# Attention: order of the row-sum matmuls, the row-sum copy-out and the output combination within a chunk step, on the tensor, scalar and vector engines

A Trainium2 kernel in raw Bass, reviewed for correctness before it was run.

## The reference

~~~python
import jax, jax.numpy as jnp
from jax import lax
import numpy as np
D_MODEL = 1024
BATCH = 1
SEQ = 2048
DEPTH = 2
DEC_BATCH = 1
DEC_SEQ = 512
PAST_LEN = 128
N_MIXERS = 2
EPS = 1e-6
N_MEM = 256
MEM_HEADS = 4
MEM_HDIM = 64
MEM_WIDTH = MEM_HEADS * MEM_HDIM
MLA_HEADS = 12
QK_NOPE = 64
QK_ROPE = 32
QK_HEAD = QK_NOPE + QK_ROPE
V_HEAD = 64
Q_LORA = 384
KV_LORA = 256
MLA_WIDTH = MLA_HEADS * V_HEAD
ROPE_BASE = 10000.0
Q_BLOCK = 128
CHUNK = 128
SG_GROUPS = 8
SG_WIDTH = 768
SG_GDIM = SG_WIDTH // SG_GROUPS
BRANCH = MLA_WIDTH + MEM_WIDTH
IN_A = Q_LORA + KV_LORA + QK_ROPE + MEM_WIDTH + BRANCH
IN_B = 2 * SG_WIDTH + MEM_WIDTH + BRANCH
N_A = (DEPTH + 1) // 2
N_B = DEPTH // 2
kernel_name = 'hybrid_mla_sgu_memory_encoder'
def rmsnorm(x, g):
    xf = x.astype(jnp.float32)
    y = xf * lax.rsqrt(jnp.mean(xf * xf, axis=-1, keepdims=True) + EPS)
    return (y * g.astype(jnp.float32)).astype(x.dtype)
def rope_tables(seq):
    inv = 1.0 / (ROPE_BASE ** (jnp.arange(0, QK_ROPE, 2, dtype=jnp.float32) / QK_ROPE))
    ang = jnp.arange(seq, dtype=jnp.float32)[:, None] * inv[None, :]
    return jnp.cos(ang), jnp.sin(ang)
def apply_rope(x, cos, sin):
    x1, x2 = jnp.split(x, 2, axis=-1)
    c = cos[None, :, None, :]
    s = sin[None, :, None, :]
    return jnp.concatenate([x1 * c - x2 * s, x1 * s + x2 * c], axis=-1).astype(x.dtype)
def block_attention(q, k, v, scale):
    B, S, H, Dk = q.shape
    Dv = v.shape[-1]
    nb = S // Q_BLOCK
    qb = q.reshape(B, nb, Q_BLOCK, H, Dk).transpose(1, 0, 2, 3, 4)
    def one_block(qblk):
        s = jnp.einsum('bqhd,bkhd->bhqk', qblk, k, preferred_element_type=jnp.float32) * scale
        p = jax.nn.softmax(s, axis=-1)
        return jnp.einsum('bhqk,bkhd->bqhd', p.astype(v.dtype), v)
    o = lax.map(one_block, qb)
    return o.transpose(1, 0, 2, 3, 4).reshape(B, S, H * Dv)
def mla_mixer(q_lat, kv_lat, k_pe, cos, sin, qlat_g, kvlat_g, w_uq, w_ukv, q_norm_g, k_norm_g):
    B, S, _ = q_lat.shape
    q = (rmsnorm(q_lat, qlat_g) @ w_uq).reshape(B, S, MLA_HEADS, QK_HEAD)
    q = rmsnorm(q, q_norm_g)
    q = jnp.concatenate([q[..., :QK_NOPE], apply_rope(q[..., QK_NOPE:], cos, sin)], axis=-1)
    kv = (rmsnorm(kv_lat, kvlat_g) @ w_ukv).reshape(B, S, MLA_HEADS, QK_NOPE + V_HEAD)
    k_nope, v = kv[..., :QK_NOPE], kv[..., QK_NOPE:]
    k_pe_h = jnp.broadcast_to(k_pe[:, :, None, :], (B, S, MLA_HEADS, QK_ROPE))
    k = rmsnorm(jnp.concatenate([k_nope, k_pe_h], axis=-1), k_norm_g)
    k = jnp.concatenate([k[..., :QK_NOPE], apply_rope(k[..., QK_NOPE:], cos, sin)], axis=-1)
    return block_attention(q, k, v, QK_HEAD ** -0.5)
def sgu_mixer(uv, v_norm_g, w_s, b_s):
    B, S, _ = uv.shape
    uv = jax.nn.gelu(uv)
    u, v = uv[..., :SG_WIDTH], uv[..., SG_WIDTH:]
    v = rmsnorm(v, v_norm_g)
    vc = v.reshape(B, S // CHUNK, CHUNK, SG_GROUPS, SG_GDIM)
    mixed = jnp.einsum('gts,bcsgd->bctgd', w_s, vc) + b_s.T[None, None, :, :, None]
    return u * mixed.reshape(B, S, SG_WIDTH)
def memory_attention(q_mem, mem, mem_g, w_mem_kv, mq_g, mk_g):
    B, S, _ = q_mem.shape
    q = rmsnorm(q_mem.reshape(B, S, MEM_HEADS, MEM_HDIM), mq_g)
    kv = rmsnorm(mem, mem_g) @ w_mem_kv
    k = rmsnorm(kv[..., :MEM_WIDTH].reshape(B, N_MEM, MEM_HEADS, MEM_HDIM), mk_g)
    v = kv[..., MEM_WIDTH:].reshape(B, N_MEM, MEM_HEADS, MEM_HDIM)
    s = jnp.einsum('bqhd,bkhd->bhqk', q, k, preferred_element_type=jnp.float32) * (MEM_HDIM ** -0.5)
    p = jax.nn.softmax(s, axis=-1)
    o = jnp.einsum('bhqk,bkhd->bqhd', p.astype(v.dtype), v)
    return o.reshape(B, S, MEM_WIDTH)
def encoder_trunk(x, mem, ln_g, w_in_a, a_qlat_g, a_kvlat_g, a_w_uq, a_w_ukv, a_q_norm_g, a_k_norm_g,
                  w_in_b, b_v_norm_g, b_w_s, b_bias, mem_norm_g, w_mem_kv, mem_q_norm_g, mem_k_norm_g, w_out):
    S = x.shape[1]
    cos, sin = rope_tables(S)
    for i in range(DEPTH):
        h = rmsnorm(x, ln_g[i])
        j = i // N_MIXERS
        if i % N_MIXERS == 0:
            p = h @ w_in_a[j]
            q_lat, kv_lat, k_pe, q_mem, gate = jnp.split(
                p, [Q_LORA, Q_LORA + KV_LORA, Q_LORA + KV_LORA + QK_ROPE,
                    Q_LORA + KV_LORA + QK_ROPE + MEM_WIDTH], axis=-1)
            o_mix = mla_mixer(q_lat, kv_lat, k_pe, cos, sin, a_qlat_g[j], a_kvlat_g[j], a_w_uq[j],
                              a_w_ukv[j], a_q_norm_g[j], a_k_norm_g[j])
        else:
            p = h @ w_in_b[j]
            uv, q_mem, gate = jnp.split(p, [2 * SG_WIDTH, 2 * SG_WIDTH + MEM_WIDTH], axis=-1)
            o_mix = sgu_mixer(uv, b_v_norm_g[j], b_w_s[j], b_bias[j])
        o_mem = memory_attention(q_mem, mem, mem_norm_g[i], w_mem_kv[i], mem_q_norm_g[i], mem_k_norm_g[i])
        o = jnp.concatenate([o_mix, o_mem], axis=-1) * jax.nn.silu(gate)
        x = x + o @ w_out[i]
    return x
def setup_inputs(seed: int = 0) -> dict:
    key = jax.random.key(seed)
    ks = jax.random.split(key, 22)
    f = jnp.float32
    def nrm(k, shape, scale):
        return jax.random.normal(k, shape, f) * scale
    def gain(k, shape):
        return 1.0 + 0.02 * jax.random.normal(k, shape, f)
    return {
        'x_prompt': nrm(ks[0], (BATCH, SEQ, D_MODEL), 1.0),
        'x_sample': nrm(ks[1], (DEC_BATCH, DEC_SEQ, D_MODEL), 1.0),
        'mem_prompt': nrm(ks[2], (BATCH, N_MEM, D_MODEL), 1.0),
        'mem_sample': nrm(ks[3], (DEC_BATCH, N_MEM, D_MODEL), 1.0),
        'ln_g': gain(ks[4], (DEPTH, D_MODEL)),
        'w_in_a': nrm(ks[5], (N_A, D_MODEL, IN_A), D_MODEL ** -0.5),
        'a_qlat_g': gain(ks[6], (N_A, Q_LORA)),
        'a_kvlat_g': gain(ks[7], (N_A, KV_LORA)),
        'a_w_uq': nrm(ks[8], (N_A, Q_LORA, MLA_HEADS * QK_HEAD), Q_LORA ** -0.5),
        'a_w_ukv': nrm(ks[9], (N_A, KV_LORA, MLA_HEADS * (QK_NOPE + V_HEAD)), KV_LORA ** -0.5),
        'a_q_norm_g': gain(ks[10], (N_A, QK_HEAD)),
        'a_k_norm_g': gain(ks[11], (N_A, QK_HEAD)),
        'w_in_b': nrm(ks[12], (N_B, D_MODEL, IN_B), D_MODEL ** -0.5),
        'b_v_norm_g': gain(ks[13], (N_B, SG_WIDTH)),
        'b_w_s': nrm(ks[14], (N_B, SG_GROUPS, CHUNK, CHUNK), CHUNK ** -0.5),
        'b_bias': 1.0 + 0.1 * jax.random.normal(ks[15], (N_B, SG_GROUPS, CHUNK), f),
        'mem_norm_g': gain(ks[16], (DEPTH, D_MODEL)),
        'w_mem_kv': nrm(ks[17], (DEPTH, D_MODEL, 2 * MEM_WIDTH), D_MODEL ** -0.5),
        'mem_q_norm_g': gain(ks[18], (DEPTH, MEM_HDIM)),
        'mem_k_norm_g': gain(ks[19], (DEPTH, MEM_HDIM)),
        'w_out': nrm(ks[20], (DEPTH, BRANCH, D_MODEL), BRANCH ** -0.5),
    }
def reference(x_prompt, x_sample, mem_prompt, mem_sample, ln_g, w_in_a, a_qlat_g, a_kvlat_g, a_w_uq,
              a_w_ukv, a_q_norm_g, a_k_norm_g, w_in_b, b_v_norm_g, b_w_s, b_bias, mem_norm_g, w_mem_kv,
              mem_q_norm_g, mem_k_norm_g, w_out):
    y_prompt = encoder_trunk(x_prompt, mem_prompt, ln_g, w_in_a, a_qlat_g, a_kvlat_g, a_w_uq, a_w_ukv,
                             a_q_norm_g, a_k_norm_g, w_in_b, b_v_norm_g, b_w_s, b_bias, mem_norm_g,
                             w_mem_kv, mem_q_norm_g, mem_k_norm_g, w_out)
    y_sample = encoder_trunk(x_sample, mem_sample, ln_g, w_in_a, a_qlat_g, a_kvlat_g, a_w_uq, a_w_ukv,
                             a_q_norm_g, a_k_norm_g, w_in_b, b_v_norm_g, b_w_s, b_bias, mem_norm_g,
                             w_mem_kv, mem_q_norm_g, mem_k_norm_g, w_out)
    return (y_prompt, y_sample)
_drawn_inputs = setup_inputs
def setup_inputs(seed=0):
    import zlib
    import numpy as np
    out = dict(_drawn_inputs(seed))
    spreads = {}
    factors = {'ln_g': 4.082,
     'a_qlat_g': 8.0,
     'a_kvlat_g': 8.0,
     'a_q_norm_g': 8.0,
     'a_k_norm_g': 8.0,
     'b_v_norm_g': 8.0,
     'mem_norm_g': 8.0,
     'mem_q_norm_g': 8.0,
     'mem_k_norm_g': 8.0}
    for name, (base, spread) in spreads.items():
        noise = np.random.default_rng([zlib.crc32(name.encode()), seed]).standard_normal(out[name].shape)
        drawn = base * np.exp(spread * noise) if base else spread * noise
        out[name] = __import__('jax').numpy.asarray(drawn.astype(out[name].dtype))
    for name, factor in factors.items():
        out[name] = (out[name] * factor).astype(out[name].dtype)
    return out
~~~

## The kernel before

This version passed the check below.

Parts that the change does not touch are left out, as marked.

~~~python
from contextlib import ExitStack
import numpy as np
import concourse.bass as bass
from concourse import mybir
ALU = mybir.AluOpType
ACT = mybir.ActivationFunctionType
AX = mybir.AxisListType
F32 = mybir.dt.float32
F32R = mybir.dt.float32r
P = 128
D = 1024
KD = D // P
PROMPT, SAMPLE, MEM = 2048, 512, 256
TOK = PROMPT + SAMPLE
TILES = TOK // P
PT_TILES = PROMPT // P
MEM_TILES = 2 * MEM // P
EPS = 1e-6
QL, KVL, RP, NOPE, VH, NH = 384, 256, 32, 64, 64, 12
QK = NOPE + RP
LATK = (QL + KVL) // P
MH, MHD = 4, 64
MW = MH * MHD
MIX = 768
SGG, SGD = 8, 96
BLK = 512
def f32(ap):
    return ap.bitcast(F32)
def run_pairs(eng, pairs, step):
    for u in range(2):
        step(0, u, True, False)
    with eng.Fori(1, pairs - 1) as j:
        for u in range(2):
            step(j, u, False, False)
    for u in range(2):
        step(pairs - 1, u, False, True)
class Space:
    def __init__(self, nc, name):
# ... lines 39 to 46 left out
    def sb(self, name, shape, dt=F32):
        return self.ctx.enter_context(self.nc.sbuf_tensor(f"{self.name}_{name}", shape, dt))
    def ps(self, name, shape):
        return self.ctx.enter_context(self.nc.psum_tensor(f"{self.name}_{name}", shape, F32))
    def sem(self, name):
        self.sems.append(self.nc.alloc_semaphore(f"{self.name}_{name}"))
# ... lines 53 to 105 left out
class NormTranspose:
    N = TILES + MEM_TILES
# ... lines 108 to 188 left out
def latents(nc, K, A, rows_of, hT, latT, kpe_all):
    QW, KW = QL, KVL + RP
# ... lines 191 to 339 left out
def heads(nc, K, A, latT, kpe_all, qT, kT, vS):
    G, HPG = 3, 4
    with Space(nc, "hd") as s:
# ... lines 343 to 373 left out
        MADE = 13
        NP = TILES // 2
        with nc.Block() as block:
# ... lines 377 to 504 left out
            def _(pool):
                def step(j, u, first, last):
# ... lines 507 to 512 left out
                    H = RP // 2
# ... lines 514 to 528 left out
            def _(dve):
                w.take_lo(dve)
                dve.wait_ge(tabs, 16 * 7)
                H = RP // 2
# ... lines 533 to 591 left out
class Chunk:
    PROMPTS, LAST = NH * PROMPT // BLK, NH * (PROMPT + SAMPLE) // BLK - 1
    def __init__(self, j, k):
# ... lines 595 to 599 left out
        self.sample = m >= 0
        self.pairs = 2 if self.sample else 8
        self.pieces = 4 if self.sample else 16
        p = self.PROMPTS
# ... lines 604 to 621 left out
def run_chunks(eng, step):
# ... lines 623 to 627 left out
    for n in range(Chunk.PROMPTS - 8, Chunk.LAST + 1):
        step(Chunk(0, n))
def max_pieces(c, t):
    if c.pairs == 2:
        ahead, pieces = c.ahead(2), (2 * t, 2 * t + 1)
    elif t < 5:
# ... lines 634 to 637 left out
def attention(nc, K, qT, kT, vS, omix, sums_out):
    SCALE = float(QK) ** -0.5
    with Space(nc, "at") as s:
# ... lines 641 to 659 left out
        o_ps = s.ps("o", [P, BLK])
        mxp = [s.ps(f"mxp{u}", [P, BLK]) for u in range(2)]
        misc = s.ps("misc", [P, BLK])
        (const_in, k_load, v_load, k_hi, k_lo, v_hi, v_lo, q_hi, q_lo, scored, p_in, p_hi, p_lo, summed,
         valued, mx_mm, mx_in, m4_in, neg_in, shift_mm, shifted, d_mm, d_in, up_in, o_in) = (s.sem(n) for n in (
             "const", "k_load", "v_load", "k_hi", "k_lo", "v_hi", "v_lo", "q_hi", "q_lo", "scored", "p_in",
             "p_hi", "p_lo", "summed", "valued", "mx_mm", "mx_in", "m4", "neg", "shift_mm", "shifted",
             "d_mm", "d_in", "up_in", "o_in"))
        q_load = [s.sem(f"q_load{u}") for u in range(2)]
        o_out = [s.sem(f"o_out{u}") for u in range(2)]
        SLOTS = NH + NH * SAMPLE // PROMPT
        def v_loaded(load):
            return load * 16 + 16 if not isinstance(load, int) or load < NH else NH * 16 + (load - NH + 1) * 64
        with nc.Block() as block:
            @block.sync
            def _(sp):
                def load_q(c):
                    after(sp, q_lo, c.n - 1)
                    if c.sample:
                        src = qT[c.n - c.PROMPTS, :, PROMPT:TOK]
                    else:
                        src = qT[bass.ds(c.load, 1), :, c.part * BLK:(c.part + 1) * BLK].rearrange(
                            "o d t -> (o d) t")
                    sp.dma_start(qraw[:, c.slot, :], src).then_inc(q_load[c.slot], 16)
                def load_k(load):
                    after(sp, k_lo, load * 4)
                    if isinstance(load, int) and load >= NH:
                        h0 = (load - NH) * 4
                        sp.dma_start(kraw[:].rearrange("d (h t) -> d h t", h=4),
                                     kT[h0:h0 + 4, :, PROMPT:TOK].rearrange("h d t -> d h t")
                                     ).then_inc(k_load, 16)
                    else:
                        sp.dma_start(kraw[:], kT[bass.ds(load, 1), :, 0:PROMPT].rearrange(
                            "o d t -> (o d) t")).then_inc(k_load, 16)
                def load_v(load):
                    after(sp, v_lo, load)
                    if isinstance(load, int) and load >= NH:
                        for n in range(4):
                            h = (load - NH) * 4 + n
                            sp.dma_start(vraw[:, 4 * n:4 * n + 4, :], vS[PROMPT:TOK, h * VH:(h + 1) * VH]
                                         .rearrange("(t p) n -> p t n", p=P)).then_inc(v_load, 16)
                    else:
                        sp.dma_start(vraw[:], vS[0:PROMPT, bass.ds(load * VH, VH)].rearrange(
                            "(t p) n -> p t n", p=P)).then_inc(v_load, 16)
                def store(c):
                    sp.wait_ge(o_in, c.n + 1)
                    if c.sample:
                        h = c.n - c.PROMPTS
                        dst = omix[h * VH:(h + 1) * VH, PROMPT:TOK]
                    else:
                        dst = omix[bass.ds(c.load * VH, VH), c.part * BLK:(c.part + 1) * BLK]
                    sp.dma_start(dst, ost[:, c.slot, :]).then_inc(o_out[c.slot], 16)
                    sp.wait_ge(d_in, c.n + 1)
                    if c.sample:
                        dst = sums_out[h:h + 1, PROMPT:TOK]
                    else:
                        dst = sums_out[bass.ds(c.load, 1), c.part * BLK:(c.part + 1) * BLK]
                    sp.dma_start(dst, drow[:, c.slot, :]).then_inc(o_out[c.slot], 16)
                load_q(Chunk(0, 0))
                load_k(0)
                load_v(0)
                load_q(Chunk(0, 1))
                load_q(Chunk(0, 2))
                load_q(Chunk(0, 3))
                load_k(1)
                load_v(1)
                def step(c):
                    if c.ahead(4).exists():
                        load_q(c.ahead(4))
                    more = not c.known or c.load + 2 < SLOTS
                    if c.part == 2 and more:
                        load_k(c.load + 2)
                    if c.part == 3 and more:
                        load_v(c.load + 2)
                    if not c.known or c.n > 0:
                        store(before(c, 1))
                run_chunks(sp, step)
                store(Chunk(0, Chunk.LAST))
                for u in range(2):
                    sp.wait_ge(o_out[u], 32 * (Chunk.LAST + 1) // 2)
            @block.tensor
            def _(pe):
                def scores(c, t):
                    if t == 0:
                        pe.wait_ge(shifted, c.n + 1)
                        pe.wait_ge(q_lo, c.n + 1)
                        pe.wait_ge(k_lo, c.load * 4 + 4)
                    g = (c.g0_mod + t) % 2
                    after(pe, p_hi, c.g0 + (t - 1))
                    for b in range(2):
                        ks = slice((c.tile0 + 2 * t + b) * P, (c.tile0 + 2 * t + b + 1) * P)
                        pe.matmul(sc[g][:, b, :], khi[:, c.kv, ks], qhi[:, c.quad, :], start=True,
                                  stop=False)
                        pe.matmul(sc[g][:, b, :], khi[:, c.kv, ks], qlo[:, c.quad, :], start=False,
                                  stop=False)
                        m = pe.matmul(sc[g][:, b, :], klo[:, c.kv, ks], qhi[0:QK, c.quad, :],
                                      start=False, stop=True)
                    m.then_inc(scored, 1)
                def maximum(c, pieces):
                    for n in pieces:
                        if n == 0:
                            pe.wait_ge(q_hi, c.n + 1)
                            pe.wait_ge(k_hi, c.load * 4 + 4)
                        after(pe, mx_in, c.mx0 + (n - 1))
                        qt, kb = (n, c.part) if c.sample else (n // 4, n % 4)
                        pe.matmul(mxp[n % 2][:], qhi[0:QK, c.quad, qt * P:(qt + 1) * P],
                                  khi[0:QK, c.kv, kb * BLK:(kb + 1) * BLK], start=True,
                                  stop=True).then_inc(mx_mm, 1)
                def shift(c):
                    pe.wait_ge(neg_in, c.n + 1)
                    after(pe, d_in, c.n - 1)
                    for qt in range(4):
                        m = pe.matmul(misc[0:1, qt * P:(qt + 1) * P], neg[:, qt:qt + 1], K.identr[:],
                                      start=True, stop=True)
                    m.then_inc(shift_mm, 1)
                def value(c, t):
                    if t == 0:
                        pe.wait_ge(v_lo, c.load + 1)
                        after(pe, o_in, c.n)
                    g = (c.g0_mod + t) % 2
                    pe.wait_ge(p_lo, c.g0 + (t + 1))
                    for b in range(2):
                        vt = v[:, c.kv, c.tile0 + 2 * t + b].rearrange("p a n -> p (a n)")
                        pe.matmul(o_ps[:], vt, ph[:, g, b, :], start=t == 0 and b == 0, stop=False)
                        m = pe.matmul(o_ps[:], vt, pl[:, g, b, :], start=False,
                                      stop=t == c.pairs - 1 and b == 1)
                    m.then_inc(valued, 1)
                def sums(c):
                    pe.wait_ge(summed, c.sum0 + (c.pairs - 1))
                    pe.wait_ge(shifted, c.n + 2 if c.ahead(1).exists() else c.n + 1)
                    for half in range(2):
                        m = pe.matmul(misc[0:1, :], K.ones[:, 0:1],
                                      acc[:, c.slot, half * BLK:(half + 1) * BLK], start=half == 0,
                                      stop=half == 1)
                    m.then_inc(d_mm, 1)
                pe.wait_ge(const_in, 2)
                c0 = Chunk(0, 0)
                maximum(c0, range(c0.pieces))
                shift(c0)
                scores(c0, 0)
                maximum(c0.ahead(1), range(6))
                def step(c):
                    nxt, prev = c.ahead(1), before(c, 1)
                    has_prev = not c.known or c.n > 0
                    for t in range(c.pairs):
                        if t < c.pairs - 1:
                            scores(c, t + 1)
                        maximum(*max_pieces(c, t))
                        if nxt.exists() and t == c.pairs - 1:
                            scores(nxt, 0)
                        if t > 0:
                            value(c, t - 1)
                        elif has_prev:
                            value(prev, prev.pairs - 1)
                        if has_prev and t == (1 if c.pairs == 8 else 0):
                            sums(prev)
                        if nxt.exists() and t == (5 if c.pairs == 8 else 0):
                            shift(nxt)
                run_chunks(pe, step)
                last = Chunk(0, Chunk.LAST)
                value(last, last.pairs - 1)
                sums(last)
            def split_work(c):
                if c.known and c.load + 1 >= SLOTS:
                    return []
                work = {0: [("k", 0), ("k", 1)], 1: [("k", 2), ("k", 3)], 2: [("v", 0)], 3: []}[c.part]
                at = [2, 4] if c.pairs == 8 else [1, 1]
                return [(at[n], *x) for n, x in enumerate(work)]
            @block.scalar
            def _(act):
                def hi_q(c):
                    act.wait_ge(q_load[c.slot], c.half * 16 + 16)
                    if not c.known or c.n >= 4:
                        act.wait_ge(scored, before(c, 3).g0)
                    act.copy(qhi[0:QK, c.quad, :], qraw[:, c.slot, :]).then_inc(q_hi, 1)
                def hi_k(load, kv, part, free_at):
                    act.wait_ge(k_load, load * 16 + 16)
                    after(act, scored, free_at)
                    ks = slice(part * BLK, (part + 1) * BLK)
                    act.copy(khi[0:QK, kv, ks], kraw[:, ks]).then_inc(k_hi, 1)
                def hi_v(load, kv, free_at):
                    act.wait_ge(v_load, v_loaded(load))
                    after(act, valued, free_at)
                    act.copy(v[:, kv, :, 0, :], vraw[:]).then_inc(v_hi, 1)
                def row(c):
                    act.wait_ge(shift_mm, c.n + 1)
                    act.copy(qhi[QK:QK + 1, c.quad, :], misc[0:1, :]).then_inc(shifted, 1)
                def exps(c, t):
                    g = (c.g0_mod + t) % 4
                    act.wait_ge(scored, c.g0 + (t + 1))
                    if not c.known or c.n > 0 or t >= 4:
                        if t >= 4:
                            act.wait_ge(summed, c.sum0 + max(t - 4, 1))
                        elif c.pairs == 2 or t < 4:
                            act.wait_ge(summed, c.sum0)
                    after(act, p_lo, c.g0 + (t - 1))
                    act.activation(pf[:, g, :], sc[g % 2][:].rearrange("p b n -> p (b n)"), ACT.Exp,
                                   scale=SCALE).then_inc(p_in, 1)
                    after(act, valued, c.g0 + (t - 1))
                    act.activation(ph[:, g % 2], sc[g % 2][:], ACT.Exp, scale=SCALE).then_inc(p_hi, 1)
                def upper(c):
                    act.wait_ge(valued, c.g0 + c.pairs)
                    after(act, o_in, c.n)
                    act.copy(up[:], o_ps[VH:2 * VH, :]).then_inc(up_in, 1)
                def sum_row(c):
                    act.wait_ge(d_mm, c.n + 1)
                    if not c.known or c.n >= 2:
                        act.wait_ge(o_out[c.slot], c.half * 32)
                    act.copy(drow[:, c.slot, :], misc[0:1, :]).then_inc(d_in, 1)
                c0 = Chunk(0, 0)
                hi_q(c0)
                for part in range(4):
                    hi_k(0, 0, part, 0)
                hi_q(c0.ahead(1))
                hi_v(0, 0, 0)
                row(c0)
                def step(c):
                    nxt, prev = c.ahead(1), before(c, 1)
                    has_prev = not c.known or c.n > 0
                    if c.ahead(2).exists():
                        hi_q(c.ahead(2))
                    for t in range(c.pairs):
                        exps(c, t)
                        if has_prev and t == (1 if c.pairs == 8 else 0):
                            upper(prev)
                        if has_prev and t == (2 if c.pairs == 8 else 0):
                            sum_row(prev)
                        if nxt.exists() and t == (6 if c.pairs == 8 else 0):
                            row(nxt)
                        for at, what, part in split_work(c):
                            if at == t and what == "k":
                                hi_k(c.load + 1, 1 - c.kv, part, Chunk(c.j, c.k - c.part).g0)
                            elif at == t:
                                hi_v(c.load + 1, 1 - c.kv, Chunk(c.j, c.k - c.part).g0)
                run_chunks(act, step)
                upper(Chunk(0, Chunk.LAST))
                sum_row(Chunk(0, Chunk.LAST))
            @block.gpsimd
            def _(pool):
                def lo_q(c):
                    pool.wait_ge(q_hi, c.n + 1)
                    pool.tensor_tensor(qlo[0:QK, c.quad, :], qraw[:, c.slot, :],
                                       f32(qhi[0:QK, c.quad, :]), ALU.subtract).then_inc(q_lo, 1)
                def lo_k(load, kv, part):
                    pool.wait_ge(k_hi, load * 4 + (part + 1))
                    ks = slice(part * BLK, (part + 1) * BLK)
                    pool.tensor_tensor(klo[:, kv, ks], kraw[:, ks], f32(khi[0:QK, kv, ks]),
                                       ALU.subtract).then_inc(k_lo, 1)
                def lo_v(load, kv):
                    pool.wait_ge(v_hi, load + 1)
                    pool.tensor_tensor(v[:, kv, :, 1, :], vraw[:], f32(v[:, kv, :, 0, :]),
                                       ALU.subtract).then_inc(v_lo, 1)
                lo_q(Chunk(0, 0))
                for part in range(4):
                    lo_k(0, 0, part)
                lo_q(Chunk(0, 1))
                lo_v(0, 0)
                def step(c):
                    if c.ahead(2).exists():
                        lo_q(c.ahead(2))
                    for t in range(c.pairs):
                        g = (c.g0_mod + t) % 4
                        if t > 0:
                            pool.wait_ge(p_in, c.g0 + (t + 1))
                            if t == 1:
                                after(pool, d_mm, c.n - 1)
                            else:
                                pool.wait_ge(summed, c.sum0 + (t - 1))
                            pool.tensor_tensor(acc[:, c.slot, :],
                                               pf[:, (g - 1) % 4, :] if t == 1 else acc[:, c.slot, :],
                                               pf[:, g, :], ALU.add).then_inc(summed, 1)
                        for at, what, part in split_work(c):
                            if at == t and what == "k":
                                lo_k(c.load + 1, 1 - c.kv, part)
                            elif at == t:
                                lo_v(c.load + 1, 1 - c.kv)
                run_chunks(pool, step)
            @block.vector
            def _(dve):
                def maxima(c, pieces):
                    for n in pieces:
                        dve.wait_ge(mx_mm, c.mx0 + (n + 1))
                        dve.tensor_reduce(mx[:, n:n + 1], mxp[n % 2][:], AX.X, ALU.max).then_inc(mx_in, 1)
                    if len(pieces) and pieces[-1] == c.pieces - 1:
                        dve.wait_ge(mx_in, c.mx0 + c.pieces)
                        dve.tensor_reduce(m4[:], mx[:, 0:c.pieces].rearrange("p (q n) -> p q n", q=4),
                                          AX.X, ALU.max).then_inc(m4_in, 1)
                        dve.wait_ge(m4_in, c.n + 1)
                        after(dve, shift_mm, c.n)
                        dve.tensor_scalar(neg[:], m4[:], -1.0, None, ALU.mult).then_inc(neg_in, 1)
                def low(c, t):
                    g = (c.g0_mod + t) % 4
                    dve.wait_ge(p_hi, c.g0 + (t + 1))
                    after(dve, valued, c.g0 + (t - 1))
                    dve.tensor_tensor(pl[:, g % 2].rearrange("p b n -> p (b n)"), pf[:, g, :],
                                      f32(ph[:, g % 2]).rearrange("p b n -> p (b n)"),
                                      ALU.subtract).then_inc(p_lo, 1)
                def halves(c):
                    dve.wait_ge(up_in, c.n + 1)
                    if not c.known or c.n >= 2:
                        dve.wait_ge(o_out[c.slot], c.half * 32)
                    dve.tensor_tensor(ost[:, c.slot, :], o_ps[0:VH, :], up[:], ALU.add).then_inc(o_in, 1)
                dve.memset(f32(khi[QK:QK + 1, :, :]), 1.0).then_inc(const_in, 1)
                dve.memset(f32(qlo[QK:QK + 1, :, :]), 0.0).then_inc(const_in, 1)
                maxima(Chunk(0, 0), range(16))
                maxima(Chunk(0, 1), range(6))
                def step(c):
                    for t in range(c.pairs):
                        low(c, t)
                        maxima(*max_pieces(c, t))
                        if (not c.known or c.n > 0) and t == (1 if c.pairs == 8 else 0):
                            halves(before(c, 1))
                run_chunks(dve, step)
                last = Chunk(0, Chunk.LAST)
                halves(last)
class MemoryRows:
    def __init__(self, s):
        self.k_hi = s.sb("mk_hi", [P, 2, 2, 2, MEM], F32R)
        self.k_lo = s.sb("mk_lo", [P, 2, 2, 2, MEM], F32R)
        self.v = s.sb("mv", [P, 2, 2, MH, 2, MHD], F32R)
def memory_keys(nc, K, w_kv, g_k, hT, M, name):
    with Space(nc, name) as s:
        w = Weights(s, 8, [("kv", [w_kv[k * P:(k + 1) * P, :] for k in range(KD)], 2 * MW)])
        h = s.sb("h", [P, 2, 2, D], F32R)
        g = s.sb("g", [P, 1])
        sq = s.sb("sq", [P, MW])
        mean = s.sb("mean", [P, MH])
        rstd = s.sb("rstd", [P, MH])
        kn = s.sb("kn", [P, MW])
        acc = [s.ps(f"acc{u}", [P, 2 * MW]) for u in range(2)]
        pt = s.ps("pt", [P, 2, P])
        g_in, mm, squared, red, mean_in, rstd_in, v_hi, v_lo, normed, turned, k_hi, k_lo, zeroed = (
            s.sem(n) for n in ("g", "mm", "squared", "red", "mean_in", "rstd_in", "v_hi", "v_lo", "normed",
                               "turned", "k_hi", "k_lo", "zeroed"))
        h_in = [s.sem(f"h{u}") for u in range(2)]
        with nc.Block() as block:
            @block.sync
            def _(sp):
                sp.dma_start(g[:], g_k).then_inc(g_in, 16)
                w.load(sp)
                for i in range(MEM_TILES):
                    if i >= 2:
                        sp.wait_ge(mm, i - 1)
                    sp.dma_start(f32(h[:, i % 2]), hT[TILES + i]).then_inc(h_in[i % 2], 16)
            @block.tensor
            def _(pe):
                def kv(i):
                    pe.wait_ge(h_in[i % 2], 16 * (i // 2 + 1))
                    if i >= 2:
                        pe.wait_ge(v_lo, i - 1)
                        pe.wait_ge(normed, i - 1)
                    for k in range(KD):
                        if i == 0:
                            w.ready(pe, "kv", k)
                        m = product(pe, acc[i % 2][:], h[:, i % 2, 0, k * P:(k + 1) * P],
                                    h[:, i % 2, 1, k * P:(k + 1) * P], w.hi["kv"][:, k],
                                    w.lo["kv"][:, k], k == 0, k == KD - 1)
                    m.then_inc(mm, 1)
                kv(0)
                for i in range(MEM_TILES):
                    if i + 1 < MEM_TILES:
                        kv(i + 1)
                    pe.wait_ge(normed, i + 1)
                    if i >= 1:
                        pe.wait_ge(k_lo, 4 * i)
                    for n in range(2):
                        m = pe.transpose(pt[:, n, :], kn[:, n * P:(n + 1) * P], K.ident[:])
                    m.then_inc(turned, 1)
            @block.gpsimd
            def _(pool):
                pool.memset(f32(M.k_hi[:]), 0.0).then_inc(zeroed, 1)
                pool.memset(f32(M.k_lo[:]), 0.0).then_inc(zeroed, 1)
                for i in range(MEM_TILES):
                    pool.wait_ge(mean_in, i + 1)
                    pool.tensor_tensor(rstd[:], mean[:], K.mhalf[:, 0:MH], ALU.pow).then_inc(rstd_in, 1)
            @block.scalar
            def _(act):
                w.round_hi(act)
                act.wait_ge(g_in, 16)
                act.wait_ge(zeroed, 2)
                for i in range(MEM_TILES):
                    a = acc[i % 2]
                    act.wait_ge(mm, i + 1)
                    if i >= 1:
                        act.wait_ge(red, i)
                    act.activation(sq[:], a[:, 0:MW], ACT.Square, scale=float(MHD) ** -0.5
                                   ).then_inc(squared, 1)
                    act.copy(M.v[:, i // 2, i % 2, :, 0, :],
                             a[:, MW:].rearrange("p (h n) -> p h n", h=MH)).then_inc(v_hi, 1)
                    act.wait_ge(turned, i + 1)
                    for n in range(2):
                        for e in range(2):
                            act.activation(
                                M.k_hi[e * MHD:(e + 1) * MHD, i // 2, n, e, (i % 2) * P:(i % 2 + 1) * P],
                                pt[e * MHD:(e + 1) * MHD, n, :], ACT.Copy,
                                scale=g[e * MHD:(e + 1) * MHD, 0:1]).then_inc(k_hi, 1)
            @block.vector
            def _(dve):
                w.take_lo(dve)
                dve.wait_ge(g_in, 16)
                dve.wait_ge(zeroed, 2)
                for i in range(MEM_TILES):
                    a = acc[i % 2]
                    dve.wait_ge(v_hi, i + 1)
                    dve.tensor_tensor(M.v[:, i // 2, i % 2, :, 1, :],
                                      a[:, MW:].rearrange("p (h n) -> p h n", h=MH),
                                      f32(M.v[:, i // 2, i % 2, :, 0, :]), ALU.subtract).then_inc(v_lo, 1)
                    dve.tensor_reduce(mean[:], sq[:].rearrange("p (h n) -> p h n", h=MH), AX.X,
                                      ALU.add).then_inc(red, 1)
                    dve.wait_ge(red, i + 1)
                    dve.tensor_scalar(mean[:], mean[:], EPS, 1.0, ALU.add, ALU.mult).then_inc(mean_in, 1)
                    dve.wait_ge(rstd_in, i + 1)
                    if i >= 1:
                        dve.wait_ge(turned, i)
                    dve.tensor_tensor(kn[:].rearrange("p (h n) -> p h n", h=MH),
                                      a[:, 0:MW].rearrange("p (h n) -> p h n", h=MH),
                                      rstd[:].rearrange("p (h o) -> p h o", o=1).broadcast_to(
                                          [P, MH, MHD]), ALU.mult).then_inc(normed, 1)
                    dve.wait_ge(k_hi, 4 * i + 4)
                    for n in range(2):
                        for e in range(2):
                            ps = slice(e * MHD, (e + 1) * MHD)
                            cs = slice((i % 2) * P, (i % 2 + 1) * P)
                            dve.scalar_tensor_tensor(
                                M.k_lo[ps, i // 2, n, e, cs], pt[ps, n, :], g[ps, 0:1],
                                f32(M.k_hi[ps, i // 2, n, e, cs]), ALU.mult,
                                ALU.subtract).then_inc(k_lo, 1)
                dve.wait_ge(k_lo, 4 * MEM_TILES)
def tile_back(j, u, back):
    i = j * 2 + (u - back)
    return i, (u - back) % 2, not isinstance(i, int) or 0 <= i < TILES
def memory_attention(nc, K, w_q, g_q, hT, M, omix, name):
    SC = float(MHD) ** -0.5
    with Space(nc, name) as s:
        w = Weights(s, 8, [("q", [w_q[k * P:(k + 1) * P, :] for k in range(KD)], MW)])
        h = s.sb("h", [P, 2, 2, D], F32R)
        g = s.sb("g", [P, 1])
        sq = s.sb("sq", [P, MW])
        mean = s.sb("mean", [P, MH])
        rstd = s.sb("rstd", [P, MH])
        qn = s.sb("qn", [P, MW])
        q_hi = s.sb("qT_hi", [P, 2, P], F32R)
        q_lo = s.sb("qT_lo", [P, 2, P], F32R)
        top = s.sb("top", [P, MH])
        ntop = s.sb("ntop", [P, MH])
        total = s.sb("total", [P, MH])
        inv = s.sb("inv", [P, MH])
        e = s.sb("e", [P, MH, MEM])
        pn = s.sb("pn", [P, 2, MH, MEM])
        p_hi = s.sb("p_hi", [P, MH * 2, P], F32R)
        p_lo = s.sb("p_lo", [P, MH * 2, P], F32R)
        up = s.sb("up", [MHD, MH * P])
        ost = s.sb("ost", [MHD, 2, MH * P])
        q_ps = s.ps("q", [P, MW])
        t_ps = s.ps("t", [P, 2, P])
        s_ps = s.ps("s", [P, MH, MEM])
        p_ps = s.ps("p", [P, MH * 2, P])
        o_ps = s.ps("o", [P, MH * P])
        (g_in, mm, squared, red, mean_in, rstd_in, normed, turned, qh, ql, scored, top_in, ntop_in, exps,
         inv_in, pn_in, p_turned, ph, plo, valued, up_in, o_in) = (s.sem(n) for n in (
             "g_in", "mm", "squared", "red", "mean_in", "rstd_in", "normed", "turned", "qh", "ql", "scored",
             "top_in", "ntop_in", "exps", "inv_in", "pn_in", "p_turned", "ph", "plo", "valued", "up_in",
             "o_in"))
# ... lines 1123 to 1291 left out
def gating(nc, K, w_g, hT, omix, ogT, name, sums=None, inv_s=None):
    FT, NB = D // P, TOK // BLK
    with Space(nc, name) as s:
# ... lines 1295 to 1310 left out
        N = NB * FT
        def divided(n):
            return sums is not None and n % FT < MIX // P
        arrived, count = [], [0, 0, 0]
        for n in range(N):
            count[n % 3] += 48 if divided(n) else 16
            arrived.append(count[n % 3])
        with nc.Block() as block:
            @block.sync
            def _(sp):
# ... lines 1321 to 1328 left out
                def load_o(n):
# ... lines 1330 to 1334 left out
                    if divided(n):
                        for e in range(2):
                            sp.dma_start(r[e * VH:(e + 1) * VH, n % 3, :],
                                         inv_s[2 * f + e:2 * f + e + 1, ts].broadcast_to([VH, BLK])
                                         ).then_inc(o_in[n % 3], 16)
                if sums is not None:
                    flat = sums.rearrange("h t -> (h t)").rearrange("(p n) -> p n", p=P)
                    sp.dma_start(rows[:], flat).then_inc(rows_in, 16)
                for k in range(KD):
# ... lines 1344 to 1348 left out
                load_h(1)
                if sums is not None:
                    sp.wait_ge(inv_in, 1)
                    sp.dma_start(inv_s.rearrange("h t -> (h t)").rearrange("(p n) -> p n", p=P),
# ... lines 1353 to 1403 left out
            def _(dve):
                w.take_lo(dve)
                if sums is not None:
                    dve.wait_ge(rows_in, 16)
                    dve.reciprocal(rows[:], rows[:]).then_inc(inv_in, 1)
# ... lines 1409 to 1664 left out
def build(nc, A):
    def scratch(name, shape):
        return nc.dram_tensor(name, shape, F32, kind="Internal").ap()
# ... lines 1668 to 1672 left out
    omix = scratch("omix", [D, TOK])
    sums = scratch("sums", [NH, TOK])
    inv_s = scratch("inv_s", [NH, TOK])
    ogT = scratch("ogT", [TILES, P, 2, D])
# ... lines 1677 to 1685 left out
    with Space(nc, "all") as s:
        K = constants(nc, s)
        with Space(nc, "kpe") as s2:
            kpe_all = s2.sb("kpe", [P, TILES, RP])
            latents(nc, K, A, rows(A["x"]), hT, latT, kpe_all)
            heads(nc, K, A, latT, kpe_all, qT, kT, vS)
        attention(nc, K, qT, kT, vS, omix, sums)
        for layer in range(2):
            w_in = A["w_in_a"] if layer == 0 else A["w_in_b"]
# ... lines 1695 to 1697 left out
            with Space(nc, f"mem{layer}") as s2:
                M = MemoryRows(s2)
                memory_keys(nc, K, A["w_mem_kv"][layer], A["g_mem"][layer, 1], hT, M, f"mk{layer}")
                memory_attention(nc, K, w_in[:, q0:q0 + MW], A["g_mem"][layer, 0], hT, M, omix,
                                 f"ma{layer}")
            extra = dict(sums=sums, inv_s=inv_s) if layer == 0 else {}
            gating(nc, K, w_in[:, q0 + MW:q0 + MW + D], hT, omix, ogT, f"ga{layer}", **extra)
            src, dst = (A["x"], x1) if layer == 0 else (x1, A["y"])
# ... lines 1706 to 1709 left out
def constants(nc, s):
    K = Consts()
# ... lines 1712 to 1739 left out
def kernel(x_prompt, x_sample, mem_prompt, mem_sample, ln_g, w_in_a, a_qlat_g, a_kvlat_g, a_w_uq, a_w_ukv,
# ... lines 1741 to 1746 left out
    H = RP // 2
# ... lines 1748 to 1768 left out
    for name, a in arrays.items():
        a = np.ascontiguousarray(a)
        ins[f"in_{name}"] = a
        A[name] = nc.dram_tensor(f"in_{name}", a.shape, mybir.dt.from_np(a.dtype), kind="ExternalInput").ap()
    A["y"] = nc.dram_tensor("out_y", [TOK, D], F32, kind="ExternalOutput").ap()
# ... lines 1774 to 1777 left out
~~~

## The change

The change reorders work inside each attention chunk step. The tensor engine issues the previous chunk's row-sum matmuls at pair 1, ahead of that pair's value matmuls, so they fill time in which the value product would wait for the output bank. The scalar engine copies the sums out at pair 1 in two-pair sample chunks to match. The vector engine combines the two output halves before its block maxima, so the output bank is released to the next value product sooner.

~~~diff
--- before.py
+++ after.py
@@ -806,14 +806,14 @@
                             scores(c, t + 1)
                         maximum(*max_pieces(c, t))
                         if nxt.exists() and t == c.pairs - 1:
                             scores(nxt, 0)
+                        if has_prev and t == 1:
+                            sums(prev)
                         if t > 0:
                             value(c, t - 1)
                         elif has_prev:
                             value(prev, prev.pairs - 1)
-                        if has_prev and t == (1 if c.pairs == 8 else 0):
-                            sums(prev)
                         if nxt.exists() and t == (5 if c.pairs == 8 else 0):
                             shift(nxt)
                 run_chunks(pe, step)
                 last = Chunk(0, Chunk.LAST)
@@ -881,9 +881,9 @@
                     for t in range(c.pairs):
                         exps(c, t)
                         if has_prev and t == (1 if c.pairs == 8 else 0):
                             upper(prev)
-                        if has_prev and t == (2 if c.pairs == 8 else 0):
+                        if has_prev and t == (2 if c.pairs == 8 else 1):
                             sum_row(prev)
                         if nxt.exists() and t == (6 if c.pairs == 8 else 0):
                             row(nxt)
                         for at, what, part in split_work(c):
@@ -965,11 +965,11 @@
                 maxima(Chunk(0, 1), range(6))
                 def step(c):
                     for t in range(c.pairs):
                         low(c, t)
-                        maxima(*max_pieces(c, t))
                         if (not c.known or c.n > 0) and t == (1 if c.pairs == 8 else 0):
                             halves(before(c, 1))
+                        maxima(*max_pieces(c, t))
                 run_chunks(dve, step)
                 last = Chunk(0, Chunk.LAST)
                 halves(last)
 class MemoryRows:
~~~

## The check

The check is the build for the chip, then a run in the instruction-level simulator with its race detector on. The run must end, and the outputs must be finite and agree with the reference within bounds. The ways it can end:

A. it passes
B. a data race: two accesses to the same memory (SBUF, PSUM or DRAM) that nothing orders, a PSUM bank conflict among them
C. a semaphore race: a wait that different increments can meet, or an increment or clear that is not ordered with a wait and can change what the wait sees
D. deadlock or hang: instructions wait on each other for ever, whether the build finds the cycle, the simulator stops, or the run times out
E. NaN or inf turns up in an output or on the way
F. wrong values: finite, but they differ from the reference by more than the check allows
G. a read of memory that was never written or still holds another tile's data, or an access out of bounds
H. the build refuses the kernel: no space, an operand or instruction that the hardware rules do not allow, or a check of the builder such as low-precision accumulation
I. the chip stops the program with an error

## The review, before the run

**Least trusted place: `misc` in two-pair (sample) chunks.** One PSUM bank carries two things in turn. `shift(c)` writes it and `row(c)` reads it; `sums(prev)` writes it and `sum_row(prev)` reads it. The handover is by these waits:
- `sums(prev)` waits `shifted >= prev.n + 2`, which means `row(c)` is done.
- `shift(nxt)` runs `after(pe, d_in, c.n - 1)` with its own `c = nxt`. In step `c` that is `d_in >= c.n`, which means `sum_row(prev)` is done.
- `sum_row(prev)` waits `d_mm >= prev.n + 1`, which means `sums(prev)` is done.

So the tensor queue must issue `sums(prev)` before `shift(nxt)`.

**Eight-pair steps.** `sums(prev)` is at t = 1, `sum_row(prev)` at t = 2, `shift(nxt)` at t = 5 and `row(nxt)` at t = 6. The order holds.

**Two-pair steps.** `sums(prev)` is now under `t == 1`, but `shift(nxt)` still has `t == (5 if c.pairs == 8 else 0)`, so it comes first.

The first sample chunk is n = PROMPTS = 12·2048/512 = 48, with LAST = 59. The engines there stand as follows:
- TensorE, t = 0: `scores(48,1)`, `maximum`, `value(47,7)`, then `shift(49)`. It needs `neg_in >= 50`, which can be met, and `d_in >= 48`.
- `d_in` rises once per `sum_row`. Chunks 0..46 give 47. The 48th is `sum_row(47)`, which needs `d_mm >= 48`. That comes from `sums(47)`, queued behind the blocked `shift(49)`.
- ScalarE, t = 0: `exps(48,0)`, `upper(47)`, then `row(49)`, which waits `shift_mm >= 50`. Only 49 shifts (0..48) have been issued. `sum_row(47)` is now at t = 1, behind this wait.
- The others then dry up. Pool waits for the second `p_in` of chunk 48, VectorE waits for its `p_hi` at t = 1, and SP waits in `store(47)` on `d_in >= 48`.

Nothing else increments `d_in` or `d_mm`. The cycle closes on every run. The old text had `sums(prev)` at t = 0 just before `shift(nxt)`, and `sum_row(prev)` just before `row(nxt)`, so it ran.

**Checked and found safe, chunks 0 to 47:**
- `sums(prev)` before `value(c,0)`: it needs `summed` for all of prev and `shifted >= c.n + 1`. Pool's last add depends on `exps(prev,7)`, and `row(c)` ran at t = 6 of the previous step. Neither needs `value(c,0)`.
- `acc`: Pool reuses a slot only after `after(pool, d_mm, c.n - 1)`, unchanged.
- `o_ps`: `value(c,0)` waits `o_in >= c.n`, `halves` waits `up_in`, and `upper` waits `valued`. Moving `halves` earlier on VectorE drops no wait.
- `halves(prev)` before `maxima` at t = 1: `upper(prev)` follows `exps(c,1)`, whose scores and `value(prev,7)` were issued at t = 0. TensorE's t = 1 maximum pieces (8 and 9) need pieces 6 and 7, reduced at t = 0. There is no cycle.
- `halves(prev)` before `maxima` in sample steps: `upper(prev)` needs `value(prev, last)`, which TensorE issues before it blocks. There is no second cycle.
- `mx`, `m4`, `neg`: their sequence inside `maxima` and the waits on `mx_in`, `m4_in` and `shift_mm` are unchanged.
- `pf`, `ph`, `pl`: their reuse depends on `summed`, `p_lo` and `valued`, not on where `sums` sits.
- `drow`, `ost`: their writers still wait `o_out[c.slot] >= c.half * 32`.
- Semaphores: each keeps its one producing engine and its count per chunk, so no wait becomes ambiguous.
- Shapes, dtypes, space and numerics are untouched. The operands are the same and only the issue order differs.

No earlier fault shows. The waits that guard each buffer are kept, so the first failure should be the stop at chunk 48.

Chances: A 2%, B 2%, C 1%, D 93%, E 0.5%, F 0.5%, G 0.5%, H 0.4%, I 0.1%.

Forecast: D.

## The result

The version deadlocked.

~~~text
DeadlockException: Deadlock detected!
simulate(): machine quiescent with 18 timeline(s) still parked — deadlock:
  core 0 I-10926: parked on SemWait { wait: SyncWait { sync_type: semaphore, id: 111, ant_name: Some("at_p_in"), wait_mode: sem_ge_imm, wait_value: Some(386), wait_reg: None }, receive_overhead_ns: 8 }
  core 0 I-13013: parked on SemWait { wait: SyncWait { sync_type: semaphore, id: 112, ant_name: Some("at_p_hi"), wait_mode: sem_ge_imm, wait_value: Some(386), wait_reg: None }, receive_overhead_ns: 11 }
  core 0 I-3332: parked on SemWait { wait: SyncWait { sync_type: semaphore, id: 123, ant_name: Some("at_d_in"), wait_mode: sem_ge_imm, wait_value: Some(48), wait_reg: None }, receive_overhead_ns: 0 }
  core 0 I-7390: parked on DeviceAcquire { device: Engine { engine: PE, component: WAIT_STAGE }, role: OTHER, parts: DeviceParts { mask: 65535, mode: 0 } }
  core 0 I-7390: parked on SemWait { wait: SyncWait { sync_type: semaphore, id: 123, ant_name: Some("at_d_in"), wait_mode: sem_ge_imm, wait_value: Some(48), wait_reg: None }, receive_overhead_ns: 29 }
  core 0 I-7391: parked on DeviceAcquire { device: Engine { engine: PE, component: WAIT_STAGE }, role: OTHER, parts: DeviceParts { mask: 65535, mode: 0 } }
  core 0 I-7392: parked on DeviceAcquire { device: Engine { engine: PE, component: WAIT_STAGE }, role: OTHER, parts: DeviceParts { mask: 65535, mode: 0 } }
  core 0 I-7393: parked on DeviceAcquire { device: Engine { engine: PE, component: WAIT_STAGE }, role: OTHER, parts: DeviceParts { mask: 65535, mode: 0 } }
  core 0 I-7395: parked on DeviceAcquire { device: Engine { engine: PE, component: WAIT_STAGE }, role: OTHER, parts: DeviceParts { mask: 65535, mode: 0 } }
  core 0 I-7397: parked on DeviceAcquire { device: Engine { engine: PE, component: WAIT_STAGE }, role: OTHER, parts: DeviceParts { mask: 65535, mode: 0 } }
  core 0 I-7400: parked on DeviceAcquire { device: Engine { engine: PE, component: WAIT_STAGE }, role: OTHER, parts: DeviceParts { mask: 65535, mode: 0 } }
  core 0 I-9735: parked on SemWait { wait: SyncWait { sync_type: semaphore, id: 120, ant_name: Some("at_shift_mm"), wait_mode: sem_ge_imm, wait_value: Some(50), wait_reg: None }, receive_overhead_ns: 8 }
  core 0 I-9738: parked on DeviceAcquire { device: Engine { engine: Activation, component: WAIT_STAGE }, role: OTHER, parts: DeviceParts { mask: 65535, mode: 0 } }
  Core 0: PE waits for ACT, ACT waits for PE.
  The program has branches, so an instruction said to be still to come may never run.
[cut]
~~~

## The repair

A later version passed the same check. Against the failing version:

~~~diff
--- before.py
+++ after.py
@@ -801,19 +801,19 @@
                 def step(c):
                     nxt, prev = c.ahead(1), before(c, 1)
                     has_prev = not c.known or c.n > 0
                     for t in range(c.pairs):
                         if t < c.pairs - 1:
                             scores(c, t + 1)
                         maximum(*max_pieces(c, t))
                         if nxt.exists() and t == c.pairs - 1:
                             scores(nxt, 0)
-                        if has_prev and t == 1:
+                        if has_prev and t == (1 if c.pairs == 8 else 0):
                             sums(prev)
                         if t > 0:
                             value(c, t - 1)
                         elif has_prev:
                             value(prev, prev.pairs - 1)
                         if nxt.exists() and t == (5 if c.pairs == 8 else 0):
                             shift(nxt)
                 run_chunks(pe, step)
                 last = Chunk(0, Chunk.LAST)
@@ -876,19 +876,19 @@
                 def step(c):
                     nxt, prev = c.ahead(1), before(c, 1)
                     has_prev = not c.known or c.n > 0
                     if c.ahead(2).exists():
                         hi_q(c.ahead(2))
                     for t in range(c.pairs):
                         exps(c, t)
                         if has_prev and t == (1 if c.pairs == 8 else 0):
                             upper(prev)
-                        if has_prev and t == (2 if c.pairs == 8 else 1):
+                        if has_prev and t == (2 if c.pairs == 8 else 0):
                             sum_row(prev)
                         if nxt.exists() and t == (6 if c.pairs == 8 else 0):
                             row(nxt)
                         for at, what, part in split_work(c):
                             if at == t and what == "k":
                                 hi_k(c.load + 1, 1 - c.kv, part, Chunk(c.j, c.k - c.part).g0)
                             elif at == t:
                                 hi_v(c.load + 1, 1 - c.kv, Chunk(c.j, c.k - c.part).g0)
                 run_chunks(act, step)
~~~

## Which parts matter

Each of these was run through the same check:

- only the part of the repair at lines 810 to 810 (from `if has_prev and t == 1:`) of the failing version: deadlocked, as before
- only the part of the repair at lines 885 to 885 (from `if has_prev and t == (2 if c.pairs == 8 else 1):`) of the failing version: deadlocked, as before

## Why

**The fault.** `misc` is one PSUM bank with two uses that alternate. `shift` writes it for `row`, and `sums` writes it for `sum_row`. `shift(nxt)` must not overwrite a row of sums that has not been copied out, so it carries `after(pe, d_in, c.n - 1)`. That wait can be met only if two orders hold: TensorE issues `sums(prev)` before `shift(nxt)`, and ScalarE issues `sum_row(prev)` before `row(nxt)`.

In an eight-pair step they hold: sums at t = 1, `sum_row` at t = 2, shift at t = 5, row at t = 6. In a two-pair step the change put both producers at t = 1, by `if has_prev and t == 1:` and `t == (2 if c.pairs == 8 else 1)`. `shift(nxt)` and `row(nxt)` stayed at t = 0.

**Order in the first two-pair step.** `PROMPTS` is 12·2048/512 = 48, so this is c.n = 48, with prev = 47 and nxt = 49.
- TensorE queue: `value(47,7)`, then `shift(49)` (waiter, t = 0), later `sums(47)` (t = 1).
- ScalarE queue: `exps(48,0)`, `upper(47)`, then `row(49)` (waiter, t = 0), later `exps(48,1)` and `sum_row(47)` (t = 1).

`shift(49)` waits for `d_in` 48, which only `sum_row(47)` gives. That instruction stands behind `row(49)`, which waits for `shift_mm` 50, given only by `shift(49)`. In addition, `sum_row(47)` waits for `d_mm` 48, which comes from `sums(47)`, behind `shift(49)`.

**The message agrees.** `at_d_in` 48 appears twice. The one with PE wait-stage entries is `shift(49)`; the other is SP in `store(47)`, whose wait is `c.n + 1` = 48. `at_shift_mm` 50 is `row(49)`. Forty-eight prompt chunks of eight pairs give a `g0` of 384 for chunk 48, so `at_p_in` and `at_p_hi` at 386 are Pool's second pair and VectorE's `low(48,1)`. Both starve because `exps(48,1)` is behind `row(49)`. These two and SP are victims. The cycle itself is the line `PE waits for ACT, ACT waits for PE.`

**The repair.** Both lines are needed, and the part runs show it.
- Only line 810 repaired: `sums(47)` is issued before `shift(49)`, but `sum_row(47)` still stands behind `row(49)`. The cycle `shift(49)` → `sum_row(47)` → `row(49)` → `shift(49)` remains. It deadlocked.
- Only line 885 repaired: `sum_row(47)` comes before `row(49)`, but it waits for `sums(47)`, which still stands behind `shift(49)`. It deadlocked.

With both, each queue issues the sums half before the shift half in every step. This cures the fault and does not silence the check: no wait is removed, and `misc` is guarded as before.

**What has nothing to do with it.** The repaired version keeps `sums(prev)` ahead of the value matmuls and `halves` ahead of `maxima`, and it passed. Those two moves did not cause the deadlock.

**Not settled.** The messages of the two part runs are not printed, so the exact waits at which they stopped are read from the code. The bodies of `after` and of most of `Chunk` are left out; the wait values in the message fit the numbers used here. Moving `shift` and `row` later in two-pair steps instead is not run.

## On a chip

It would hang on a chip as well: two in-order instruction streams each wait for a semaphore increment that stands behind the other's wait, whatever the timing. This rests on the code and on the Trainium skill: its PSUM page gives ScalarE a strict FIFO queue and has matmuls start and complete in program order, and "Debugging Trainium Hangs" lists an unsatisfiable set of semaphore waits as a cause of hangs.

## The review in hindsight

The review was right in both letter and cause. The deciding step was to take the eight-pair and the two-pair steps separately and write out each engine's queue: "`sums(prev)` is now under `t == 1`, but `shift(nxt)` still has `t == (5 if c.pairs == 8 else 0)`, so it comes first." It then put numbers on the waits, `d_in >= 48` against 47 increments and `shift_mm >= 50` against 49, and both values stand in the tool's message.

It also followed the other queues to where they would stop. Pool at the second `p_in`, VectorE at `p_hi` for t = 1 and SP in `store(47)` are the remaining semaphore waits in the printed part of the message.

It closed the other two moves, `sums` ahead of `value` and `halves` ahead of `maxima`, by naming the waits each depends on. The passing repair keeps both moves, which bears that out. No real flaw shows.

## What to carry to other kernels

When a producer is moved later in one engine's queue, list every wait already ahead of its new place and ask whether any of them, directly or through another engine, needs that producer. Do this for each variant of the loop body: here the eight-pair steps were fine and only the two-pair steps closed the cycle. When one buffer serves two handovers in turn, check that the issue order on the writing engine and on the reading engine both agree with the order that the buffer's waits demand. Here the two engines agreed with each other, shift before sums and `row` before `sum_row`, but not with `after(pe, d_in, c.n - 1)`; mending the order on one engine alone still deadlocked.
